# A change to a kernel

A Trainium2 kernel in raw Bass. Each change is traced through the code before it is run; then its result is given, and at the end why.

## The inputs

From the reference program:

~~~python
D_MODEL = 1024
BATCH = 1
SEQ = 512
DEPTH = 2
HEAD_DIM = 64
N_A_LAYERS = DEPTH // 2
N_B_LAYERS = DEPTH - N_A_LAYERS
MEM_LEN = 256
MEM_HEADS = 4
MEM_W = MEM_HEADS * HEAD_DIM
CONV_W = D_MODEL - MEM_W
CONV_K = 31
NSA_HEADS = (D_MODEL - MEM_W) // HEAD_DIM
NSA_W = NSA_HEADS * HEAD_DIM
NSA_KV_GROUPS = 2
HEADS_PER_GROUP = NSA_HEADS // NSA_KV_GROUPS
CMP_L = 32
CMP_STRIDE = 16
CMP_HID = 256
SEL_L = 64
N_SEL = 16
WIN = 512
Q_BLOCK = 128
D_FF = 4 * D_MODEL
KV_W = 6 * NSA_KV_GROUPS * HEAD_DIM
A_IN_W = 2 * CONV_W + MEM_W
B_IN_W = NSA_W + MEM_W + 3 * NSA_HEADS
DEPTH_2 = 1
RWKV_HEADS = 8
RWKV_WIDTH = RWKV_HEADS * HEAD_DIM
ATT_Q_HEADS = 8
ATT_KV_HEADS = 2
ATT_GROUP = ATT_Q_HEADS // ATT_KV_HEADS
ATT_WIDTH = ATT_Q_HEADS * HEAD_DIM
KV_WIDTH = ATT_KV_HEADS * HEAD_DIM
WINDOW = 128
BLOCK = 128
DECAY_LORA = 32
ICLR_LORA = 32
GATE_LORA = 96
D_FF_2 = 2816
N_BRANCH = 2
RMS_EPS = 1e-6
GN_EPS = 64e-5
ATT_COLS = ATT_WIDTH + 2 * KV_WIDTH
DEPTH_3 = 1
CHUNK = 64
def setup_inputs(seed=0):
    out = dict(first_inputs(seed))
    for name, value in second_inputs(seed + 1).items():
        if name != "x":
            out[name + "_2"] = value
    for name, value in third_inputs(seed + 2).items():
        if name != "x":
            out[name + "_3"] = value
    return out
def setup_inputs(seed=0):
    import zlib
    import numpy as np
    out = dict(_drawn_inputs(seed))
    spreads = {}
    factors = {'b_gate_b': 8.0, 'cmp_pe_k': 3.62, 'b_ada_3': 4.495, 'ssm_d_3': 5.839, 'b_glu_3': 6.192}
    for name, (base, spread) in spreads.items():
        noise = np.random.default_rng([zlib.crc32(name.encode()), seed]).standard_normal(out[name].shape)
        drawn = base * np.exp(spread * noise) if base else spread * noise
        out[name] = __import__('jax').numpy.asarray(drawn.astype(out[name].dtype))
    for name, factor in factors.items():
        out[name] = (out[name] * factor).astype(out[name].dtype)
    return out
~~~

## The kernel

This version passes the check below. Parts that the changes do not touch are left out, as marked.

~~~python
from contextlib import ExitStack
from typing import Callable, NamedTuple
import numpy as np
import concourse.bass as bass
from concourse import mybir
F = mybir.dt.float32
R = mybir.dt.float32r
I32 = mybir.dt.int32
ALU = mybir.AluOpType
ACT = mybir.ActivationFunctionType
AX = mybir.AxisListType
MUL, ADD, SUB, MAX, MIN = ALU.mult, ALU.add, ALU.subtract, ALU.max, ALU.min
# ... lines 13 to 15 left out
        self.sem, self.by, self.n, self.of = sem, by, 0, {}
        self.named = set()
    def up(self, *name):
        self.n += self.by
        if name:
            self.mark(*name)
        return self.sem, self.by
# ... lines 23 to 25 left out
        self.of[name] = self.n
    def at(self, *name):
        return self.sem, (self.of.get(name, 0) if Clock.draft else self.of[name])
    def now(self):
        return self.sem, self.n
# ... lines 31 to 35 left out
    def take(self, *key):
        i, m = self.n, len(self.tiles)
        self.n += 1
        if Clock.draft:
            self.keys.append(key)
            self.slot[key] = self.tiles[i % m]
        assert self.keys[i] == key
        free = (None, 0) if i < m else self.given.get(self.keys[i - m], (None, 0))
        assert Clock.draft or i < m or free[1], self.keys[i - m]
        return self.slot[key], free
    def of(self, *key):
        return self.slot.get(key, self.tiles[0]) if Clock.draft else self.slot[key]
    def give(self, clock, *key):
        up = clock.up(*key)
        self.given[key] = clock.now()
        return up
# ... lines 52 to 56 left out
    def then_inc(self, sem, by):
        return self
# ... lines 59 to 62 left out
    def wait_ge(self, sem, v):
        if v > self.met.get(id(sem), 0):
            self.met[id(sem)] = v
            if self.eng is not None:
                self.eng.wait_ge(sem, v)
    def dma(self, dst, src):
        return IDLE if self.eng is None else self.eng.dma_start(dst, src)
class Pe(Seq):
    def mm(self, out, lhsT, rhs, start, stop):
        if self.eng is None:
            return IDLE
        return self.eng.matmul(out, lhsT, rhs, start=start, stop=stop, skip_group_check=True)
    def tr(self, out, src, ident):
        return IDLE if self.eng is None else self.eng.transpose(out, src, ident)
# ... lines 77 to 80 left out
    def f(self, out, src, func, bias=None, scale=1.0, accum=None):
        if self.eng is None:
            return IDLE
        kw = {} if accum is None else {"accum_out": accum}
        if bias is not None:
            kw["bias"] = bias
        return self.eng.activation(out, src, func, scale=scale, **kw)
class Vec(Seq):
    def tt(self, out, a, b, op):
        return IDLE if self.eng is None else self.eng.tensor_tensor(out, a, b, op)
    def ts(self, out, a, s1, op0, s2=None, op1=None):
        if self.eng is None:
            return IDLE
        if op1 is None:
            return self.eng.tensor_scalar(out, a, s1, None, op0)
        return self.eng.tensor_scalar(out, a, s1, s2, op0, op1)
    def stt(self, out, a, s, b, op0, op1):
        return IDLE if self.eng is None else self.eng.scalar_tensor_tensor(out, a, s, b, op0, op1)
    def red(self, out, src, op, negate=False):
        if self.eng is None:
            return IDLE
        return self.eng.tensor_reduce(out, src, AX.X, op, negate=True) if negate else \
            self.eng.tensor_reduce(out, src, AX.X, op)
    def cp(self, out, src):
        return IDLE if self.eng is None else self.eng.tensor_copy(out, src)
    def recip(self, out, src):
        return IDLE if self.eng is None else self.eng.reciprocal(out, src)
    def set(self, out, v):
        return IDLE if self.eng is None else self.eng.memset(out, v)
# ... lines 110 to 122 left out
    for _ in gen:
# ... lines 124 to 129 left out
class Net:
    NRAW, NSPL = 3, 3
    def __init__(self, nc, ctx, A, out):
# ... lines 133 to 135 left out
        self.P, self.C, self.D, self.G = Clock(sem("pe")), Clock(sem("act")), Clock(sem("dve")), Clock(sem("pool"))
        banks = [ctx.enter_context(nc.psum_tensor(f"bank{i}", [128, 512], F)) for i in range(8)]
        self.ps, self.po = Ring(banks[0:6]), Ring(banks[6:8])
        sb = self.sb
# ... lines 140 to 147 left out
        self.rb = sb("rb", [128, 512])
        self.rounded = sb("rounded", [128, 512], R)
# ... lines 150 to 155 stand in the diff
        self.act_base = -(-nc.sbuf_base // 32) * 32
        self.ah, self.al = sb("ah", [128, 8, 512], R), sb("al", [128, 8, 512], R)
        self.stage_base = -(-nc.sbuf_base // 32) * 32
        self.raw_in = [Clock(sem(f"raw_in{i}"), 16) for i in range(self.NRAW)]
        self.x_in = [Clock(sem(f"x_in{k}"), 16) for k in range(8)]
        self.small_in = {n: Clock(sem(f"in_{n}"), 16) for n in ("cst", "masks", "mem", "w2k", "w2v", "ssm")}
# ... lines 162 to 170 left out
        self.ident, self.ones = c("ident"), c("ones")
        self.loads, self.raw_free, self.split_free, self.ada_at, self.u_before, self.query_load = [], {}, {}, {}, {}, {}
        self.layout()
    def sb(self, name, shape, dt=F, ctx=None):
        self.n += 1
        return (ctx or self.ctx).enter_context(self.nc.sbuf_tensor(f"{name}_{self.n}", shape, dt))
    def tiles_at(self, base, end, shapes, rounded=()):
        out, o = {}, 0
        for n, shape in shapes.items():
            self.n += 1
            out[n] = self.nc.alloc_sbuf_tensor_at(f"{n}_{self.n}", [128, *shape], R if n in rounded else F,
                                                  offset=base + o)
            o += -(-4 * int(np.prod(shape)) // 32) * 32
        assert base + o <= end, base + o - end
        return out
# ... lines 186 to 189 left out
    def c(self, name):
        o, n = CST[name]
        return self.cst[:, o:o + n]
    def p(self, name, j=0, n=1):
        o, _ = PAR[name]
# ... lines 195 to 199 left out
    def load(self, kind, src, kt, nw, after, gain=None):
# ... lines 201 to 205 left out
    def slab(self, W, r0, kt, c0, nw, after=None, gain=None):
        src = W[r0:r0 + kt * 128, c0:c0 + nw].rearrange("(k p) n -> p k n", p=128)
# ... lines 208 to 214 left out
    def barrier(self, e, own, name, banks=False):
# ... lines 216 to 222 left out
        for i, (kind, src, kt, nw, after, gain) in enumerate(self.loads):
# ... lines 224 to 239 left out
        for i, (kind, src, kt, nw, after, gain) in enumerate(self.loads):
# ... lines 241 to 264 left out
    def lin(self, e, name, W, r0, kt, cols, act, ready=None, staggered=True, after=None,
            between=None, gain=None, start=0, behind=None, ahead=None, held=None):
        P = self.P
        per = 2048 // (kt * 128) if kt in (1, 2, 4, 8) else 2
        n = start
        while n < len(cols):
# ... lines 271 to 276 left out
            for turn in ([list(range(m))] if staggered and n == 0 else [[i] for i in range(m)]):
                banks = []
# ... lines 279 to 300 left out
    def lin_opening(self, e, parts, act, high, low, order=range(8)):
        P, rows, slabs = self.P, [], []
# ... lines 303 to 323 left out
    def lin_tok(self, e, name, W, r0, kt, c0, nw, act, nt, ready=None, between=None, gain=None, after=None,
                amid=None):
        P = self.P
        banks = []
# ... lines 328 to 357 left out
        bank, free = self.ps.take(name, "sum")
# ... lines 359 to 364 left out
        bank, free = self.ps.take(name, "sum")
# ... lines 366 to 380 left out
    def root_act(self, a, name, n, d, eps, after, ring=None):
# ... lines 382 to 405 left out
    def running_sum_pe(self, e, name, after, ring=None):
        bank, free = (ring or self.ps).take(name, "sum")
# ... lines 408 to 410 left out
    def roots_pe(self, e, name, after, by_token, ring=None):
# ... lines 412 to 467 left out
    def scaled_dve(self, d, name, x, gain, kt, n, hi, lo, free, bias=None, amid=None):
        D = self.D
# ... lines 470 to 489 left out
    def high_act(self, a, name, kt, n, hi, free, bias=None, amid=None):
# ... lines 491 to 500 left out
    def headnorm_roots_act(self, a, name, src, nt, ready, ss, sq, scale=1.0 / 64, eps=None):
        C = self.C
# ... lines 503 to 509 left out
        a.f(ss[:, :], ss[:, :], ACT.Sqrt, scale=scale, bias=self.c("eps6") if eps is None else eps).then_inc(
            *C.up(name, "root"))
    def headnorm_turned_act(self, a, name, nt, heads, gain, dst):
        for pr in range(heads // 2):
            a.wait_ge(*self.P.at(name, "turned", pr))
            a.f(dst(pr), self.ps.of(name, "turned", pr)[:, 0:128 * nt], ACT.Copy, scale=gain(pr)).then_inc(
# ... lines 516 to 519 left out
    def headnorm_dve(self, d, name, src, nt, heads, ss, sq):
        D = self.D
# ... lines 522 to 526 left out
        d.recip(ss[:, :], ss[:, :]).then_inc(*D.up())
# ... lines 528 to 532 left out
    def headnorm_pe(self, e, name, src, nt, heads):
        for pr in range(heads // 2):
# ... lines 535 to 539 left out
            i.then_inc(*self.P.up(name, "turned", pr))
    NP, NT, NSM = 6, 4, 8
    def attention_tiles(self, sc):
        return dict(p=[self.sb("p", [128, 512], F, sc) for _ in range(self.NP)],
                    pt=[self.sb("pt", [128, 512], F, sc) for _ in range(self.NT - 2)] + self.sq.tiles,
                    st=self.sb("st", [128, self.NSM, 4, 2], F, sc))
    def small_of(self, T, i, n=1):
        t = T["st"][:, i // 2 % self.NSM, :, :]
        return [t[:, c, i % 2:i % 2 + n] for c in range(4)]
    def stream(self, e, bank, n, cols=None):
# ... lines 550 to 558 stand in the diff
                bank, free = self.ps.take(name, "s", i)
                e.wait_ge(*free)
                banks.append(bank)
            if s == 0:
                self.stream(e, banks[0], streams.get(0, 0))
                for r in ready:
                    e.wait_ge(*r)
            for (i, u), bank in zip(pair, banks):
# ... lines 567 to 577 stand in the diff
                    bank, free = self.ps.take(name, "turned", i)
                    e.wait_ge(*free)
                    if i % 2 == 0:
                        self.stream(e, bank, streams.get(s, 0))
# ... lines 582 to 592 left out
            for j in range(len(pair[0][1]["v"]) if pair else 0):
                for i, u in pair:
                    bank, half, qt, first, last, opens, ends = u["o"]
                    o = self.po.of(name, "o", bank)[64 * half:64 * half + 64, 128 * qt:128 * qt + 128]
                    v, w = u["v"][j]
                    end = j == len(u["v"]) - 1
# ... lines 599 to 609 stand in the diff
                nm, sm, rc, es = self.small_of(T, i)
                a.wait_ge(*self.D.at(name, "max", i))
                if i >= self.NP:
                    a.wait_ge(*self.P.at(name, "turned", i - self.NP))
                a.f(T["p"][i % self.NP][:, 0:nk], self.ps.of(name, "s", i)[:, 0:nk], ACT.Exp, bias=nm,
                    accum=sm).then_inc(*self.ps.give(C, name, "s", i))
                if units[i].get("sink") is not None:
                    a.f(es, units[i]["sink"], ACT.Exp, bias=nm, scale=-1.0).then_inc(*C.up(name, "sink", i))
            i = 2 * s - 3
            if 0 <= i < len(units):
                w, nb = min(128, units[i]["nk"]), -(-units[i]["nk"] // 128)
                a.wait_ge(*self.P.at(name, "turned", i))
                if i >= self.NT:
# ... lines 623 to 636 stand in the diff
                if i < len(units):
                    u = units[i]
                    nm = self.small_of(T, i)[0]
# ... lines 640 to 642 left out
                    d.red(nm, self.ps.of(name, "s", i)[:, 0:u["nk"]], MAX, negate=True).then_inc(
                        *(D.up(name, "max", i) if u.get("sink") is None else D.up()))
                    if u.get("sink") is not None:
                        d.wait_ge(*D.now())
                        d.tt(nm, nm, u["sink"], MIN).then_inc(*D.up(name, "max", i))
            i = 2 * s - 4
            if 0 <= i < len(units):
# ... lines 650 to 653 left out
                d.cp(T["pt"][i % self.NT][0:w, 0:128 * nb], self.ps.of(name, "turned", i)[0:w, 0:128 * nb]).then_inc(
                    *self.ps.give(D, name, "turned", i))
            i = 2 * s - 2
            if 0 <= i < len(units):
                u = units[i]
                nm, sm, rc, es = self.small_of(T, i, 2)
                d.wait_ge(*self.C.at(name, "s", i + 1))
                if u.get("sink") is not None:
                    d.wait_ge(*self.C.at(name, "sink", i + 1))
                    d.tt(sm, sm, es, ADD).then_inc(*D.up())
                    d.wait_ge(*D.now())
                if u.get("guard"):
                    d.ts(sm, sm, 1e-30, MAX).then_inc(*D.up())
                    d.wait_ge(*D.now())
                d.recip(rc, sm).then_inc(*D.up())
                d.wait_ge(*D.now())
                for i in (i, i + 1):
                    u, rc = units[i], self.small_of(T, i)[2]
                    p = T["p"][i % self.NP][:, 0:u["nk"]]
                    if u["scale"] is None:
# ... lines 674 to 680 stand in the diff
        sb = self.sb
        with ExitStack() as s0:
            self.mk = [sb("mk", [128, 2, 256], F, s0) for _ in range(2)]
            self.mv = [sb("mv", [128, 2, 256], F, s0) for _ in range(2)]
            with ExitStack() as s1:
# ... lines 686 to 698 left out
                with ExitStack() as s2:
                    self.mem_at = dict(p=[sb("p", [128, 256], F, s2) for _ in range(self.NP)],
                                       pt=[sb("pt", [128, 256], F, s2) for _ in range(self.NT - 2)] + self.sq.tiles,
                                       st=st)
            self.mlp1_t = [self.mlp_tiles(s0), self.mlp_tiles(s0)]
# ... lines 704 to 715 stand in the diff
                with ExitStack() as s2:
                    self.bq, self.gf = sb("qt", [128, 4, 1024], F, s2), sb("gf", [128, 512], F, s2)
                    self.kss = sb("ss", [128, 16], F, s2)
# ... lines 719 to 724 stand in the diff
    def norm_tiles(self, nt, heads, sc):
        w = heads * 64
        return (self.sb("ss", [128, nt * heads], F, sc),
                [self.sb("hsq", [128, w], F, sc) for _ in range(2 if w <= 512 else 1)])
# ... lines 729 to 752 left out
    def mem_units(self, l, qm, h0, pair0):
        units = []
        for h, qt in self.head_pairs(4):
            hs = slice(64 * (h % 2), 64 * (h % 2) + 64)
            units.append(dict(
                q=qm[hs, h // 2, 128 * qt:128 * qt + 128], k=self.mk[l][hs, h // 2, :], nk=256, masks=[],
                scale=None, v=[(self.mv[l][:, j, 64 * h:64 * h + 64], 128) for j in range(2)],
# ... lines 760 to 764 left out
    def conv_pe(self, e, j, h):
        P, C, D = self.P, self.C, self.D
        banks = []
# ... lines 768 to 773 left out
        for r in range(8):
            for i in range(4):
                rows, c0 = slice(32 * i, 32 * i + 32), 256 * h + 4 * r
# ... lines 777 to 781 left out
        bank, free = self.ps.take("cv", j)
# ... lines 783 to 814 left out
    def opening_gates(self, e, W, scaled):
        bank, free = self.po.take("xin", "opening")
# ... lines 817 to 819 left out
        self.lin(e, "gate0", W, 0, 8, [768 + 128 * n for n in range(2)], self.xact, scaled,
                 between=lambda n: self.roots_pe(e, "n0", "xin", True, self.po))
    def conformer_pe(self, e):
        P, C, D = self.P, self.C, self.D
# ... lines 824 to 880 left out
        P, C, D = self.P, self.C, self.D
# ... lines 882 to 989 left out
        P, C, D = self.P, self.C, self.D
# ... lines 991 to 1086 left out
    def residual_dve(self, d, name, scale, nxt=None, squares=True):
# ... lines 1088 to 1098 left out
        n, part = i // 3, i % 3
# ... lines 1100 to 1105 left out
        bank, free = self.ps.take("ada", n)
# ... lines 1107 to 1112 left out
        D = self.D
        i, self.ada_d = self.ada_d, self.ada_d + 1
        n, part = i // 3, i % 3
# ... lines 1116 to 1138 left out
    def mlp_pe(self, e, name, gate, up, down, nt, T, ada, between=None, opening=None, last=None):
        normed = lambda k: self.D.at(f"n{name}", k)
        groups = self.mlp_groups(nt)
        def first(g):
            for p0 in range(0, len(groups[g]), 2):
# ... lines 1144 to 1147 left out
                for kind, W in (("gate", gate), ("value", up)):
                    if W is not None:
                        later = (lambda: [normed(7)]) if g or (gate and p0) else None
                        cols = [W[1] + 128 * c for c in groups[g][p0:p0 + 2]]
                        self.lin(e, (name, kind, g, p0), W[0], 0, 8, cols, self.xact, normed,
                                 between=None if g or p0 or (gate and kind == "value") else between, after=later)
# ... lines 1154 to 1193 left out
        P, C, D = self.P, self.C, self.D
# ... lines 1195 to 1212 left out
        P, C, D = self.P, self.C, self.D
# ... lines 1214 to 1236 left out
    def mlp_act(self, a, name, gated, nt, T, rooted, squares, nxt, extra=None):
# ... lines 1238 to 1248 left out
    def mlp_dve(self, d, name, gated, nt, T, add, rooted, squares, ada, nxt, turns=None, amid=None):
        P, C, D = self.P, self.C, self.D
# ... lines 1251 to 1310 left out
    def hidden_pe(self, e, name, v, W1):
        P, T, banks = self.P, self.cmp_t, []
# ... lines 1313 to 1316 left out
        for k0 in (0, 8):
# ... lines 1318 to 1320 left out
            e.wait_ge(*self.D.at(name, "blocks"))
            for m in range(2):
# ... lines 1323 to 1325 left out
                i.then_inc(*(P.up(name, "hid", m) if k0 else P.up()))
            self.raw_free[r] = P.now()
    def compressed_pe(self, e, name, v):
        P, C, T = self.P, self.C, self.cmp_t
        bank, free = self.ps.take(name, "cmp")
# ... lines 1331 to 1340 stand in the diff
        bank, free = self.ps.take("cmpk", "keys")
        e.wait_ge(*free)
        e.wait_ge(*D.at("cmpk", "cmp"))
        for g in range(2):
            i = e.tr(bank[:, 32 * g:32 * g + 31], self.cmp_t["kc"][0:31, g, :, :].rearrange("p u d -> p (u d)"),
# ... lines 1346 to 1357 left out
        C, kb = self.C, self.cmp_t["kb"]
# ... lines 1359 to 1362 left out
            a.f(kb[64:128, g, 0:511], bank[64:128, 1:512], ACT.Copy).then_inc(*self.ps.give(C, name, "turned", g))
# ... lines 1364 to 1370 stand in the diff
        a.wait_ge(*P.at("cmpk", "cmp"))
        a.f(self.cmp_t["sq"][0:31, :], self.ps.of("cmpk", "cmp")[0:31, 0:128], ACT.Square).then_inc(*C.up("cmpk", "sq"))
        ss = self.sm[0:31, 0:2]
        a.wait_ge(*D.at("cmpk", "ss"))
        a.f(ss, ss, ACT.Sqrt, scale=1.0 / 64, bias=self.c("eps6")[0:31, :]).then_inc(*C.up("cmpk", "root"))
    def keys_act(self, a):
        P, C = self.P, self.C
        a.wait_ge(*P.at("cmpk", "keys"))
        src = self.ps.of("cmpk", "keys")[:, 0:64].rearrange("p (g n) -> p g n", g=2)[:, :, 0:31]
        a.f(self.kcT[:, :, :], src, ACT.Copy, scale=self.p("k_norm_g0")).then_inc(*self.ps.give(C, "cmpk", "keys"))
        for i, dst in enumerate((self.ksT, self.kwT)):
            for g in range(2):
                a.wait_ge(*P.at("kk", "turned", i, g))
                a.f(dst[:, g, :], self.ps.of("kk", "turned", i, g)[:, :], ACT.Copy,
                    scale=self.p(f"k_norm_g{i + 1}")).then_inc(*self.ps.give(C, "kk", "turned", i, g))
    def blocks_dve(self, d, name, v, pe):
        T = self.cmp_t
# ... lines 1388 to 1393 left out
    def compressed_key_dve(self, d):
        C, D, T = self.C, self.D, self.cmp_t
        bank, ss = self.ps.of("cmpk", "cmp"), self.sm[0:31, 0:2]
        d.wait_ge(*C.at("cmpk", "sq"))
        d.red(ss, T["sq"][0:31, :].rearrange("p (g d) -> p g d", g=2), ADD).then_inc(*D.up("cmpk", "ss"))
        d.wait_ge(*C.at("cmpk", "root"))
        d.recip(ss, ss).then_inc(*D.up())
        d.wait_ge(*D.now())
        for g in range(2):
            for u in range(2):
                t = d.ts(T["kc"][0:31, g, u, :], bank[0:31, 64 * g:64 * g + 64], self.sm[0:31, g:g + 1], MUL)
                t.then_inc(*(D.up() if (g, u) != (1, 1) else self.ps.give(D, "cmpk", "cmp")))
    def nsa_units(self):
        units = []
        for pr in range(6):
            for qi in range(4):
# ... lines 1410 to 1428 stand in the diff
    GAINED = (256, 512)
    def gained_dve(self, d, c0):
        i = self.query_load.get(c0, 0)
# ... lines 1432 to 1436 left out
    def nsa_pe(self, e):
        P, C, D, A = self.P, self.C, self.D, self.A
# ... lines 1439 to 1467 left out
        bank, free = self.ps.take("bgate", "turned")
        e.wait_ge(*free)
        e.wait_ge(*C.at("bgate", "sigmoid"))
        for t in range(4):
# ... lines 1472 to 1480 stand in the diff
        self.barrier(e, P, "nsa")
    def nsa_act(self, a):
        P, C, D, A, T = self.P, self.C, self.D, self.A, self.cmp_t
        for n, w, W2 in (("w2k", T["w2"][0], A["cmp_w2_k"]), ("w2v", T["w2"][1], A["cmp_w2_v"])):
            a.dma(w[:, :, :], W2.rearrange("(k p) n -> p k n", p=128)).then_inc(*self.small_in[n].up("w2"))
        a.wait_ge(*D.at("nkv", "rt"))
        def columns(name, dst):
            for t in range(4):
                a.wait_ge(*P.at(name, t))
                a.f(dst(t), self.ps.of(name, t)[:, 0:256], ACT.Copy, scale=self.rt[:, t:t + 1]).then_inc(
# ... lines 1491 to 1510 left out
        a.wait_ge(*D.at("cmpk", "blocks"))
        self.blocks_in_act(a, "cmpv")
        a.wait_ge(*D.at("kk", "ss", 3))
        a.f(self.kss[:, :], self.kss[:, :], ACT.Sqrt, scale=1.0 / 64, bias=self.c("eps6")).then_inc(*C.up("kk", "root"))
# ... lines 1515 to 1518 left out
        self.hidden_act(a, "cmpv", 1)
        queries(512)
        self.keys_act(a)
        roots(0)
# ... lines 1523 to 1530 stand in the diff
        a.f(self.gf[:, :], self.gf[:, :], ACT.Sigmoid, bias=self.p("b_gate_b")).then_inc(*C.up("bgate", "sigmoid"))
        self.warm(a, ACT.Exp)
        self.headnorm_turned_act(a, "q1", 4, 4, lambda pr: self.p("b_q_norm_g"), lambda pr: self.bqT[:, 4 + pr, :])
        a.wait_ge(*P.at("bgate", "turned"))
        src = self.ps.of("bgate", "turned")[:, :].rearrange("p (t c) -> p t c", t=4)[:, :, 92:128]
        a.f(self.gts[:, :, :], src, ACT.Copy).then_inc(*self.ps.give(C, "bgate", "turned"))
# ... lines 1537 to 1548 stand in the diff
            d.wait_ge(*C.at("kk", "sq", t))
            d.red(self.kss[:, 4 * t:4 * t + 4], self.sq.tiles[t % 2][:, 0:256].rearrange("p (h d) -> p h d", d=64),
                  ADD).then_inc(*D.up("kk", "ss", t))
        self.blocks_dve(d, "cmpv", 1, "pe_v")
        self.gained_dve(d, 256)
        d.wait_ge(*C.at("kk", "root"))
        d.recip(self.kss[:, :], self.kss[:, :]).then_inc(*D.up())
# ... lines 1556 to 1569 left out
        for pr in (2, 3):
            d.wait_ge(*P.at("q1", "turned", pr))
            d.ts(self.bqm[:, pr - 2, :], self.ps.of("q1", "turned", pr)[:, :], self.p("mem_q_norm_g1"), MUL).then_inc(
                *self.ps.give(D, "q1", "turned", pr))
        d.wait_ge(*C.at("bgate", "turned"))
        d.ts(self.gv[:, :], self.gts[:, 0, :], self.c("rowok"), MUL).then_inc(*D.up())
        self.barrier(d, D, "bq")
        def out(d, pr):
# ... lines 1578 to 1584 stand in the diff
    RWKV_SLOT = 1
    def layout2(self):
        end = 229344
        R = self.stage_base
        mix = self.tiles_at(R, end, dict(
# ... lines 1590 to 1598 left out
        at = self.act_tiles(dict(**{f"p{i}": [512] for i in range(self.NP)},
                                 **{f"pt{i}": [512] for i in range(self.NT)}, st=[self.NSM, 4, 2]))
# ... lines 1601 to 1603 left out
        blocks = self.act_tiles(dict(D=[16, 64], DT=[16, 64], UV=[16, 128], c=[4, 256], a=[4, 256], kk=[4, 256],
                                     Pi=[4, 256]))
        half, full = [16, 64], [16, 128]
# ... lines 1607 to 1623 left out
        return dict(gr=[t["gr"] if x is None else x for x in both or (None, None)], both=both is not None, first=first,
                    hi=[t["yh0"], t["yh1"]], lo=[t["yl0"], t["yl1"]])
# ... lines 1626 to 1662 left out
        for _ in range(n):
            if next(gen, 0) == 0:
                return
    def swa_units(self):
        units, kT, at = [], self.swa_k, self.m2["at"]
        for h, qi in self.head_pairs(8):
            g, s = h // 4, slice(64 * (h % 2), 64 * (h % 2) + 64)
            j0 = max(qi - 1, 0)
            nk = 128 * (qi + 1 - j0)
            masks = [(self.causalR, nk - 128, 128)] + ([(self.prevR, 0, 128)] if qi else [])
            units.append(dict(
                q=self.swa_t["qT"][s, h // 2, 128 * qi:128 * qi + 128], k=kT[s, g, 128 * j0:128 * (qi + 1)],
                nk=nk, masks=masks, scale=None, sink=self.swa_t["ns"][:, h:h + 1],
# ... lines 1676 to 1678 left out
    def mixer2_pe(self, e):
        P, C, D, A, m = self.P, self.C, self.D, self.A, self.m2
        W, normed = A["w_in_2"][0], lambda k: D.at("nmix2", k)
        self.lin(e, "shift", W, 0, 8, [128 * n for n in range(14)], self.xact, normed,
                 between=self.roots_once(e, "nmix2", "ffn1", True))
        for c0, n in ((0, 512), (512, 256)):
            self.lin_tok(e, f"at{c0}", W, 0, 8, 1696 + c0, n, self.xact_t, 4, normed)
        def heads(n):
# ... lines 1687 to 1716 left out
    def mixer2_act(self, a):
        P, C, D, A, m = self.P, self.C, self.D, self.A, self.m2
        self.roots_act(a, "nmix2", True)
        for c0, n in ((0, 512), (512, 256)):
            for t in range(4):
                a.wait_ge(*P.at(f"at{c0}", t))
                a.f(m["at"][:, t, c0:c0 + n], self.ps.of(f"at{c0}", t)[:, 0:n], ACT.Copy,
                    scale=self.rt[:, t:t + 1]).then_inc(*self.ps.give(C, f"at{c0}", t))
        def heads(n):
# ... lines 1726 to 1740 left out
            for g in range(2 if n == 10 else 0):
                a.wait_ge(*P.at("swk", "turned", g))
                a.f(self.swa_k[:, g, :], self.ps.of("swk", "turned", g)[:, :], ACT.Copy,
                    scale=self.p("attn_k_norm")).then_inc(*self.ps.give(C, "swk", "turned", g))
# ... lines 1745 to 1762 left out
    def gates_act(self, a, name, gates, between=None, rooted=False):
# ... lines 1764 to 1777 left out
        P, C, D, m = self.P, self.C, self.D, self.m2
# ... lines 1779 to 1820 left out
        for _ in range(8):
# ... lines 1822 to 1831 left out
        at, rwc = self.load("const", self.A["rwc"].rearrange("p (k n) -> p k n", k=1), 1, NRWC, None)
# ... lines 1833 to 1850 left out
        b, free = self.ps.take("wkv", q, "ss")
# ... lines 1852 to 1870 left out
    def high_of_branch_act(self, a, name, T, br, src, tiles=range(4)):
        for k in tiles:
            a.f(T["hi"][br][:, k, :], src[:, k, :], ACT.Copy).then_inc(*self.C.up(name, "hi part", br, k))
    def low_of_branch_dve(self, d, name, T, br, src, tiles=range(4)):
# ... lines 1875 to 1883 left out
    def merge_pe(self, e, name, T, Ws, after, between=None):
        for i, (half, br) in enumerate(self.merge_order(T)):
# ... lines 1886 to 1902 left out
        for i, (half, br, n) in enumerate(order):
# ... lines 1904 to 1912 left out
        D, i = self.D, 0
        for half, br in self.merge_order(T):
# ... lines 1915 to 1952 left out
    def half(h):
        return slice(64 * h, 64 * h + 64)
# ... lines 1955 to 1990 left out
        at = lambda o, n, m: self.macc[:, o:o + n * m].rearrange("p (a b) -> p a b", b=m)
# ... lines 1992 to 2006 left out
        P, name, n = self.P, T["name"], T["n"]
# ... lines 2008 to 2010 left out
        bank = self.po.of(name, "sums")
# ... lines 2012 to 2021 left out
    def norm_squares_act(self, a, T, behind=None):
# ... lines 2023 to 2032 left out
        bank, free = self.ps.take(name, "token sums")
# ... lines 2034 to 2038 left out
        bank, free = ring.take(T["name"], "factor", i)
# ... lines 2040 to 2056 left out
        P, D, name, n = self.P, self.D, T["name"], T["n"]
# ... lines 2058 to 2061 left out
        bank = self.ps.of(name, "token sums")[:, 0:128].rearrange("p (c i) -> p c i", i=32)[:, :, 0:n]
# ... lines 2063 to 2083 left out
        D, w, g, D1 = self.D, self.fin["w"], self.p("final_norm", 0, 8), 1.0 / 1024
# ... lines 2085 to 2093 left out
        D, C, T = self.D, self.C, self.fin
# ... lines 2095 to 2115 left out
    def table_zero_act(self, a, name, part=slice(0, 4)):
# ... lines 2117 to 2126 left out
        D, T, name = self.D, self.fin, "nmix3"
# ... lines 2128 to 2149 left out
        D, w, D1 = self.D, self.ln1["w"], 1.0 / 1024
# ... lines 2151 to 2168 left out
        bank, free = self.ps.take("nffn3", "means")
# ... lines 2170 to 2175 left out
        bank = self.ps.of("nffn3", "means")
# ... lines 2177 to 2180 left out
        D, C, T = self.D, self.C, self.ln1
# ... lines 2182 to 2184 left out
        v, q, w, nm = (t[:, i, :] for i in range(4))
# ... lines 2186 to 3210 left out
class WkvDve:
# ... lines 3212 to 3298 left out
    def heads(self, q):
# ... lines 3300 to 3381 left out
    def post(self, p, late=4):
# ... lines 3383 to 3399 left out
        for h in range(2):
            d.tt(ys[:, h:8:2, :], y[h], mu[:, h:8:2].unsqueeze(2).to_broadcast([128, 4, 64]), ADD).then_inc(
# ... lines 3402 to 3407 left out
        d.red(mu, s[:, :].rearrange("p (h d) -> p h d", d=64), ADD).then_inc(
# ... lines 3409 to 3412 left out
        d.recip(mu, mu).then_inc(*D.up())
# ... lines 3414 to 3431 left out
def _constants():
# ... lines 3433 to 3443 left out
    t = 128 * np.arange(4)[None, :, None] + i[:, None, None]
# ... lines 3445 to 3450 stand in the diff
    s, u = i[:, None] % 64, i[None, :]
# ... lines 3452 to 3520 left out
PAR, NPAR = _place(list(_PARW.items()))
# ... lines 3522 to 3527 left out
def program(nc, A, out):
    with ExitStack() as ctx:
# ... lines 3530 to 3541 left out
        def _(e):
            net.tensor(Pe(e))
        @block.scalar
        def _(e):
            net.scalar(Act(e))
        @block.vector
        def _(e):
            net.vector(Vec(e))
        @block.gpsimd
        def _(e):
            net.gpsimd(Vec(e))
        @block.sync
        def _(e):
# ... lines 3555 to 3584 left out
~~~

## The check

Each version is built for the chip and then run in the instruction-level simulator with its race detector on. The run must end, and the outputs must be finite and agree with the reference within bounds. A version can fail by a data race, a semaphore race, a deadlock, NaN or inf, wrong values, a read of memory that it has not written, or a refusal by the build. The simulator fills memory that was never written with NaN and refuses most reads of bytes that still belong to an earlier tile.

## Change 1, to the kernel above

~~~diff
--- before.py
+++ after.py
@@ -150,6 +150,7 @@
         self.identR, self.causalR, self.prevR = (self.rounded[:, 128 * i:128 * i + 128] for i in range(3))
         self.cmpR = [self.rounded[:, 384 + 32 * i:416 + 32 * i] for i in range(4)]
         self.sm, self.wkv_rn = sb("sm", [128, 64]), sb("rn", [128, 32])
+        self.scr_base = -(-nc.sbuf_base // 32) * 32
         self.scr = Ring([sb(f"scr{i}", [128, 512]) for i in range(3)])
         self.sq = Ring([sb(f"sq{i}", [128, 512]) for i in range(2)])
         self.mods, self.mc, self.macc = sb("mods", [128, 48]), sb("mc", [128, 8]), sb("macc", [128, 512])
@@ -550,9 +551,69 @@
         for _ in range(n):
             i = e.mm(bank[:, :], self.identR, self.rounded[:, :] if cols is None else cols, True, True)
         return i if n else None
-    def attention_pe(self, e, name, units, T, ready, streams={}):
+    def blocks_scores_pe(self, e, name, qi):
+        P, banks = self.P, []
+        for u in range(2):
+            bank, free = self.ps.take(name, "cs", qi, u)
+            e.wait_ge(*free)
+            banks.append(bank)
+        for pr in range(6):
+            for u, bank in enumerate(banks):
+                half = slice(64 * u, 64 * u + 64)
+                e.mm(bank[:, 32 * pr:32 * pr + 31], self.bqT[half, pr, 128 * qi:128 * qi + 128],
+                     self.kcT[half, pr // 3, :], pr == 0, False)
+    def blocks_masks_pe(self, e, name, qi):
+        for u in range(2):
+            bank = self.ps.of(name, "cs", qi, u)[:, 0:192].rearrange("p (r n) -> p r n", r=6)
+            mask = self.cmpR[qi].unsqueeze(1).to_broadcast([128, 6, 32])
+            e.mm(bank, self.identR, mask, False, True).then_inc(*self.P.up(name, "cs", qi, u))
+    def blocks_turned_pe(self, e, name, qi):
+        bank, free = self.ps.take(name, "cs turned", qi)
+        e.wait_ge(*free)
+        e.wait_ge(*self.D.at(name, "cs p", qi))
+        for t in range(3):
+            i = e.tr(bank[:, 128 * t:128 * t + 128], self.cmp_p[qi % 2][:, 128 * t:128 * t + 128], self.ident)
+        i.then_inc(*self.P.up(name, "cs turned", qi))
+    def blocks_exp_act(self, a, name, qi):
+        a.wait_ge(*self.D.at(name, "cs", qi, 1))
+        a.f(self.cmp_e[:, :, :, :], self.cmp_e[:, :, :, :], ACT.Exp).then_inc(*self.C.up(name, "cs exp", qi))
+    def blocks_turned_act(self, a, name, qi):
+        a.wait_ge(*self.P.at(name, "cs turned", qi))
+        a.f(self.cmp_pT[:, :, 128 * qi:128 * qi + 128],
+            self.ps.of(name, "cs turned", qi)[:, 0:384].rearrange("p (t n) -> p t n", t=3), ACT.Copy).then_inc(
+            *self.ps.give(self.C, name, "cs turned", qi))
+    def blocks_max_dve(self, d, name, qi):
+        D = self.D
+        for u in range(2):
+            bank = self.ps.of(name, "cs", qi, u)[:, 0:192].rearrange("p (r n) -> p r n", r=6)
+            nm = self.cmp_s[:, 0, u, :]
+            d.wait_ge(*self.P.at(name, "cs", qi, u))
+            d.red(nm, bank, MAX, negate=True).then_inc(*D.up())
+            d.wait_ge(*D.now())
+            d.tt(self.cmp_e[:, u, :, :], bank, nm.unsqueeze(2).to_broadcast([128, 6, 32]), ADD).then_inc(
+                *self.ps.give(D, name, "cs", qi, u))
+    def blocks_norm_dve(self, d, name, qi):
+        D = self.D
+        ce, sm, rc = self.cmp_e[:, :, :, :], self.cmp_s[:, 1, :, :], self.cmp_s[:, 2, :, :]
+        gates = (self.gv[:, :] if qi == 0 else self.gts[:, qi, :]).rearrange("p (r u b) -> p u r b", u=2, b=3)
+        d.wait_ge(*self.C.at(name, "cs exp", qi))
+        d.red(sm, ce, ADD).then_inc(*D.up())
+        d.wait_ge(*D.now())
+        d.ts(sm, sm, 1e-30, MAX).then_inc(*D.up())
+        d.wait_ge(*D.now())
+        d.recip(rc, sm).then_inc(*D.up())
+        d.wait_ge(*D.now())
+        d.tt(rc, rc, gates[:, :, :, 0], MUL).then_inc(*D.up())
+        d.wait_ge(*D.now())
+        if qi > 1:
+            d.wait_ge(*self.P.at(name, "cs turned", qi - 2))
+        for u in range(2):
+            p = self.cmp_p[qi % 2][:, :].rearrange("p (r u n) -> p u r n", u=2, n=32)[:, u, :, :]
+            t = d.tt(p, ce[:, u, :, :], rc[:, u, :].unsqueeze(2).to_broadcast([128, 6, 32]), MUL)
+            t.then_inc(*(D.up(name, "cs p", qi) if u else D.up()))
+    def attention_pe(self, e, name, units, T, ready, streams={}, blocks=0, lag=0):
         P = self.P
-        for s in range(len(units) // 2 + 3):
+        for s in range(len(units) // 2 + 3 + lag):
             pair = [(i, units[i]) for i in (2 * s, 2 * s + 1) if i < len(units)]
             banks = []
             for i, u in pair:
@@ -567,11 +628,22 @@
                 t = e.mm(bank[:, 0:u["nk"]], u["q"], u["k"], True, not u["masks"])
                 if not u["masks"]:
                     t.then_inc(*P.up(name, "s", i))
+            if 1 <= s <= blocks:
+                self.blocks_scores_pe(e, name, s - 1)
+            i = 2 * s - 7
+            if 0 <= i < len(units) and units[i].get("tail") and units[i]["o"][6]:
+                e.wait_ge(*self.C.at(name, "cs turned", 3))
+                e.mm(self.po.of(name, "o", units[i]["o"][0])[:, :], *units[i]["tail"], False, True).then_inc(
+                    *P.up(name, "o", units[i]["o"][0]))
             for (i, u), bank in zip(pair, banks):
                 for m, (rhs, c0, n) in enumerate(u["masks"]):
                     t = e.mm(bank[:, c0:c0 + n], self.identR, rhs, False, m == len(u["masks"]) - 1)
                 if u["masks"]:
                     t.then_inc(*P.up(name, "s", i))
+            if 1 <= s <= blocks:
+                self.blocks_masks_pe(e, name, s - 1)
+            if 3 <= s < 3 + blocks:
+                self.blocks_turned_pe(e, name, s - 3)
             for i in (2 * s - 4, 2 * s - 3):
                 if 0 <= i < len(units):
                     p, nk = T["p"][i % self.NP], units[i]["nk"]
@@ -599,11 +671,13 @@
                     t = e.mm(o, v, T["pt"][i % self.NT][0:w, 128 * j:128 * j + 128], first and j == 0, last and end)
                     if end:
                         t.then_inc(*P.up(name, "v", i))
-                        if ends:
+                        if ends and not u.get("tail"):
                             P.mark(name, "o", bank)
-    def attention_act(self, a, name, units, T, out):
+    def attention_act(self, a, name, units, T, out, blocks=0, lag=0):
         C = self.C
-        for s in range(len(units) // 2 + 3):
+        for s in range(len(units) // 2 + 3 + lag):
+            if 2 <= s < 2 + blocks:
+                self.blocks_exp_act(a, name, s - 2)
             pair = [i for i in (2 * s - 2, 2 * s - 1) if 0 <= i < len(units)]
             for i in pair:
                 nk = units[i]["nk"]
@@ -623,14 +697,16 @@
                     a.wait_ge(*self.P.at(name, "v", i - self.NT))
                 a.f(T["pt"][i % self.NT][0:w, 0:128 * nb], self.ps.of(name, "turned", i)[0:w, 0:128 * nb],
                     ACT.Copy).then_inc(*self.ps.give(C, name, "turned", i))
-            i = 2 * s - 5
+            if 3 <= s < 3 + blocks:
+                self.blocks_turned_act(a, name, s - 3)
+            i = 2 * s - 5 - 2 * lag
             if 0 <= i < len(units) and units[i]["o"][6]:
                 pair = units[i]["o"][0]
                 a.wait_ge(*self.P.at(name, "o", pair))
                 out(a, pair, self.po.of(name, "o", pair))
-    def attention_dve(self, d, name, units, T, out=None, between=None):
+    def attention_dve(self, d, name, units, T, out=None, between=None, blocks=0, lag=0):
         D = self.D
-        for s in range(len(units) // 2 + 3):
+        for s in range(len(units) // 2 + 3 + lag):
             if between:
                 between()
             for i in (2 * s, 2 * s + 1):
@@ -674,7 +750,11 @@
                         d.ts(p, p, rc, MUL).then_inc(*D.up(name, "p", i))
                     else:
                         d.ts(p, p, rc, MUL, u["scale"], MUL).then_inc(*D.up(name, "p", i))
-            i = 2 * s - 5
+            if 2 <= s < 2 + blocks:
+                self.blocks_norm_dve(d, name, s - 2)
+            if 1 <= s <= blocks:
+                self.blocks_max_dve(d, name, s - 1)
+            i = 2 * s - 5 - 2 * lag
             if out and 0 <= i < len(units) and units[i]["o"][6]:
                 out(d, units[i]["o"][0])
     def layout(self):
@@ -704,12 +784,12 @@
             with ExitStack() as s1:
                 self.kvt = sb("kvt", [128, 4, 768], F, s1)
                 self.ksT, self.kwT = sb("ksT", [128, 2, 512], F, s1), sb("kwT", [128, 2, 512], F, s1)
-                self.kcT, self.vcm = sb("kcT", [128, 2, 31], F, s1), sb("vcm", [128, 128], F, s1)
+                self.kcT, self.vcm = sb("kcT", [128, 2, 31], F, s1), sb("vcm", [128, 2, 128], F, s1)
                 with ExitStack() as s2:
                     self.cmp_t = dict(
                         kb=sb("kb", [128, 2, 512], F, s2), kc=sb("kc", [128, 2, 2, 64], F, s2),
                         sq=sb("csq", [128, 128], F, s2), bx=[sb("bx", [128, 16, 2, 31], F, s2) for _ in range(2)],
-                        h1=[sb("h1", [128, 2, 62], F, s2) for _ in range(2)],
+                        h1=[sb("h1", [128, 2, 64], F, s2) for _ in range(2)],
                         w2=[sb("w2", [128, 2, 64], F, s2) for _ in range(2)])
                 self.bqT, self.bqm = sb("qT", [128, 6, 512], F, s1), sb("qm", [128, 2, 512], F, s1)
                 self.gts, self.gv = sb("gts", [128, 4, 36], F, s1), sb("gv", [128, 36], F, s1)
@@ -719,6 +799,10 @@
                     self.bss = [sb("ss", [128, 32], F, s2) for _ in range(2)]
                 with ExitStack() as s2:
                     self.nsa_at = self.attention_tiles(s2)
+                    self.cmp_e = sb("ce", [128, 2, 6, 32], F, s2)
+                    self.cmp_p = [sb("cp", [128, 384], F, s2) for _ in range(2)]
+                    self.cmp_s = sb("cs", [128, 3, 2, 6], F, s2)
+                    self.cmp_pT = self.tiles_at(self.scr_base, self.scr_base + 6144, dict(cT=[3, 512]))["cT"]
         self.layout2()
         self.layout3()
         self.chain()
@@ -1331,10 +1415,14 @@
         e.wait_ge(*free)
         e.wait_ge(*C.at(name, "hid", 1))
         e.wait_ge(*self.small_in["w2v" if v else "w2k"].at("w2"))
-        for g in range(2):
-            for k in range(2):
-                i = e.mm(bank[0:31, 64 * g:64 * g + 64], T["h1"][v][:, k, 31 * g:31 * g + 31], T["w2"][v][:, k, :],
-                         k == 0, k == 1)
+        if v:
+            e.wait_ge(*self.D.at("hidden pad"))
+        for j in range(4 if v else 1):
+            rows, n = slice(32 * j, 32 * j + (32 if v else 31)), 32 if v else 31
+            for g in range(2):
+                for k in range(2):
+                    i = e.mm(bank[rows, 64 * g:64 * g + 64], T["h1"][v][:, k, 31 * g:31 * g + n],
+                             T["w2"][v][:, k, :], k == 0, k == 1)
         i.then_inc(*P.up(name, "cmp"))
     def keys_pe(self, e):
         P, D = self.P, self.D
@@ -1364,7 +1452,7 @@
     def hidden_act(self, a, name, v):
         for m in range(2):
             a.wait_ge(*self.P.at(name, "hid", m))
-            a.f(self.cmp_t["h1"][v][:, m, :], self.ps.of(name, "hid", m)[:, 0:62], ACT.Gelu_apprx_tanh).then_inc(
+            a.f(self.cmp_t["h1"][v][:, m, 0:62], self.ps.of(name, "hid", m)[:, 0:62], ACT.Gelu_apprx_tanh).then_inc(
                 *self.ps.give(self.C, name, "hid", m))
     def compressed_key_act(self, a):
         P, C, D = self.P, self.C, self.D
@@ -1410,19 +1498,16 @@
                 nk, heads = 128 * (qi + 1), (2 * pr, 2 * pr + 1)
                 half = lambda h: slice(64 * (h % 2), 64 * (h % 2) + 64)
                 query = lambda h: self.bqT[half(h), pr, 128 * qi:128 * qi + 128]
-                g, gc = pr // 3, self.gv if qi == 0 else self.gts[:, qi, :]
-                for h in heads:
-                    units.append(dict(
-                        q=query(h), k=self.kcT[half(h), g, :], nk=31, masks=[(self.cmpR[qi], 0, 32)], guard=True,
-                        scale=gc[:, 3 * h:3 * h + 1], v=[(self.vcm[0:31, 64 * g:64 * g + 64], 31)],
-                        o=(pr, h % 2, qi, True, False, h % 2 == 0 and qi == 0, False)))
+                g, rows = pr // 3, slice(64 * (pr % 2), 64 * (pr % 2) + 64)
                 for part, (kT, vc) in enumerate(((self.ksT, 384), (self.kwT, 640))):
                     for h in heads:
                         units.append(dict(
                             q=query(h), k=kT[half(h), g, 0:nk], nk=nk, masks=[(self.causalR, 128 * qi, 128)],
                             guard=True, scale=self.gts[:, qi, 3 * h + part + 1:3 * h + part + 2],
                             v=[(self.kvt[:, j, vc + 64 * g:vc + 64 * g + 64], 128) for j in range(qi + 1)],
-                            o=(pr, h % 2, qi, False, part == 1, False, part == 1 and h % 2 == 1 and qi == 3)))
+                            o=(pr, h % 2, qi, part == qi == 0, False, part == qi == h % 2 == 0,
+                               part == 1 and h % 2 == 1 and qi == 3),
+                            tail=(self.vcm[rows, g, :], self.cmp_pT[rows, pr // 2, :])))
         return units + self.mem_units(1, self.bqm, 12, 6)
     def query_half(self, i):
         return dict(nt=4, ss=self.bss[i], sq=self.sq.tiles), lambda t: self.bq[:, t, 512 * i:512 * i + 512]
@@ -1472,9 +1557,9 @@
             i = e.tr(bank[:, 128 * t:128 * t + 128], self.gf[:, 128 * t:128 * t + 128], self.ident)
         i.then_inc(*P.up("bgate", "turned"))
         self.barrier(e, P, "bq")
-        streams = {0: 6, 2: 8, **{s: 2 for s in range(3, 72, 3)}}
+        streams = {0: 6, 2: 8, **{s: 2 for s in range(7, 50) if (s - 2) % 8 < 4}}
         self.attention_pe(e, "nsa", self.nsa_units(), self.nsa_at, [C.at("q1", "turned", 1), D.at("q1", "turned", 3)],
-                          streams)
+                          streams, 4, 1)
         self.lin(e, "out1", A["w_out"][1], 0, 8, [128 * n for n in range(8)], self.xact,
                  lambda k: D.at("nsa", "o", k), held=lambda n: [D.at("nsa", "p", 16)] if n else [])
         P.mark("used", "out1")
@@ -1523,8 +1608,10 @@
         queries(768)
         roots(1)
         a.wait_ge(*P.at("cmpv", "cmp"))
-        a.f(self.vcm[0:31, :], self.ps.of("cmpv", "cmp")[0:31, 0:128], ACT.Copy).then_inc(
-            *self.ps.give(C, "cmpv", "cmp"))
+        src = self.ps.of("cmpv", "cmp")[:, 0:128].rearrange("p (g d) -> p g d", g=2)
+        for w in range(2):
+            t = a.f(self.vcm[:, :, 64 * w:64 * w + 64], src, ACT.Copy, scale=self.c(f"rows{w}"))
+            t.then_inc(*(self.ps.give(C, "cmpv", "cmp") if w else C.up()))
         self.headnorm_turned_act(a, "q0", 4, 8, lambda pr: self.p("b_q_norm_g"), lambda pr: self.bqT[:, pr, :])
         self.warm(a, ACT.Sigmoid)
         a.wait_ge(*D.at("bgate", "rooted"))
@@ -1537,12 +1624,13 @@
         self.barrier(a, C, "bq")
         def out(a, pr, bank):
             a.f(self.ah[:, pr, :], bank[:, :], ACT.Copy).then_inc(*C.up("nsa", "o", pr))
-        self.attention_act(a, "nsa", self.nsa_units(), self.nsa_at, out)
+        self.attention_act(a, "nsa", self.nsa_units(), self.nsa_at, out, 4, 1)
         self.tiles_act(a, "out1", self.after_nsa)
         self.barrier(a, C, "nsa")
     def nsa_dve(self, d):
         P, C, D = self.P, self.C, self.D
         d.set(self.sm[:, 60:61], 64e-6).then_inc(*D.up("eps of queries"))
+        d.set(self.cmp_t["h1"][1][:, :, 62:64], 0.0).then_inc(*D.up("hidden pad"))
         self.roots_dve(d, "nkv", False)
         self.blocks_dve(d, "cmpk", 0, "pe_k")
         for t in range(4):
@@ -1578,7 +1666,7 @@
             d.wait_ge(*C.at("nsa", "o", pr))
             d.tt(self.al[:, pr, :], self.po.of("nsa", "o", pr)[:, :], self.ah[:, pr, :].bitcast(F), SUB).then_inc(
                 *self.po.give(D, "nsa", "o", pr))
-        self.attention_dve(d, "nsa", self.nsa_units(), self.nsa_at, out)
+        self.attention_dve(d, "nsa", self.nsa_units(), self.nsa_at, out, None, 4, 1)
         D.mark("out1", "rb free")
         self.residual_dve(d, "out1", lambda n: 1.0, self.after_nsa)
         self.barrier(d, D, "nsa")
@@ -3445,6 +3533,7 @@
     c["cmpmask"] = np.where(16 * np.arange(32)[None, None, :] + 31 <= t, 0.0, -1e30).reshape(128, 128)
     c["e32"] = (q % 32 == k[:, :32])
     c["rowok"] = (i[:, None] >= 31)
+    c["rows0"], c["rows1"] = (i[:, None] % 64 < 32), (i[:, None] % 64 >= 32)
     c["eps6"] = np.full((128, 1), 1e-6)
     c["eps5"] = np.full((128, 1), 1e-5)
     c["epsg"] = np.full((128, 1), 64e-5)
~~~

### Trace

1. Hunks in order.
 - `scr_base` is recorded before the three `scr` tiles.
 - New `blocks_*` methods for PE, ACT and DVE. Keys are `"cs"` (two banks per qi), `"cs turned"` (one bank per qi), `"cs exp"` and `"cs p"`. Tiles are `cmp_e`, `cmp_p[2]`, `cmp_s` and `cmp_pT`.
 - `attention_pe`, `attention_act` and `attention_dve` gain `blocks` and `lag`, and PE gains a tail matmul into the `po` bank.
 - Layout: `vcm` becomes [128,2,128] and `h1` becomes [128,2,64]. The new tiles sit after `nsa_at`, and `cmp_pT` is laid over `scr`.
 - `compressed_pe` writes four row blocks for v; `hidden_act` writes columns 0:62.
 - `nsa_units` drops the compressed units and adds `tail`; the streams table changes.
 - `vcm` is written twice, with scales `rows0` and `rows1`; `"hidden pad"` is a memset; calls pass `4, 1`; two constants are added.

2. Score banks. `blocks_scores_pe` writes columns 32·pr to 32·pr+30 with start only at pr 0. Is column 31 of each group ever unwritten? The start matmul clears the written bits of the whole 2 KiB bank on the quadrants written (the Trainium skill, PSUM page). `blocks_masks_pe` then covers all 192 columns without start, so it adds on 31 columns of each group and overwrites the 32nd. That column has 16·31+31 = 527, above every t, so it holds -1e30. u=0 and u=1 use different row halves but different banks. Closed by the mask's `[128, 6, 32]` output.

3. Head order. `cmp_p` is laid out `(r u n)`, so head h=2r+u sits at 32h. Three transposes put head h at rows 32·(h%4) of block h//4. The tail takes rows 64·(pr%2), block pr//2, which are heads 2pr and 2pr+1. `vcm` columns 64w are nonzero only where row%64 lies in half w, so output partitions 64u.. receive head u. Gates `(r u b)` match index 3h+b. For qi 0 and t<31, every exponent is exp(0)=1, the sum is 32, and `gv` zeroes the row. The arithmetic agrees.

4. Value padding. For g=1, `31 * g:31 * g + 32` reads columns 31 to 62. Who writes column 62? `d.set(...[:, :, 62:64], 0.0)` does, and PE waits on `"hidden pad"`. For g=0, row 31 takes g=1's first hidden value, which is finite; its probability is zero, since column 31 is masked or the row is gated to zero. Closed.

5. New tiles. `cmp_e` is written whole by the two `tt` calls (u=0,1) before exp, `cmp_p` is written whole by two strided products, and `cmp_pT` is written for all four qi before the tail's wait on `"cs turned", 3`. `cmp_pT` needs 3·512·4 = 6144 bytes, exactly the three `scr` tiles. Use of `scr` in omitted lines during this stage cannot be checked. The SBUF total cannot be formed from the printed lines.

6. PSUM ring. `self.ps` is `Ring(banks[0:6])`. Take number n waits for the release of take n-6: `self.given.get(self.keys[i - m], ...)`. Each step takes the pair's two `"s"` banks, then two `"cs"` banks (s 1 to 4), one `"cs turned"` (s 3 to 6), then two `"turned"` (units 2s-4 and 2s-3). Numbering from the stage's first take:
 - s=0: 0 s0, 1 s1.
 - s=1: 2 s2, 3 s3, 4 cs0a, 5 cs0b.
 - s=2: 6 s4, 7 s5, 8 cs1a, 9 cs1b, 10 turned0, 11 turned1.
 - s=3: 12 s6, 13 s7, 14 cs2a, 15 cs2b, 16 cs-turned0, 17 turned2, 18 turned3.

7. Does step 2 go through? Takes 6 and 7 need s0 and s1, released by the exps of ACT step 1. Takes 8 and 9 need s2 and s3, released by ACT step 2 before it reaches its wait on turned 1. ACT step 2 opens with `blocks_exp_act` for qi 0, which needs DVE's step 1 `blocks_max_dve`; that follows PE's step 1 masks. Takes 10 and 11 need cs0a and cs0b, released by the same DVE call. Step 2 passes.

8. Step 3. Takes 12 and 13 need s4 and s5, which ACT releases in step 3 (`(2 * s - 2, 2 * s - 1)` gives 4, 5). Takes 14 and 15 need cs1a and cs1b, released by DVE step 2. Take 16 needs turned0, copied by DVE in step 2 (`i = 2 * s - 4`). Take 17 needs turned1, copied by ACT in step 2 (`i = 2 * s - 3`). Take 18, turned3, needs take 12, which is s6, from the very same step: seven takes on six banks.

9. Who releases s6? Only ACT: `accum=sm).then_inc(*self.ps.give(C, name, "s", i))`. Its pair contains unit 6 at s=4. Before ACT reaches s=4 it must finish s=3, where i = 2·3-3 = 3 and `a.wait_ge(*self.P.at(name, "turned", i))` waits for turned 3. PE gives that increment only after take 18's `e.wait_ge(*free)`. So PE waits for ACT's exp of unit 6, and ACT waits for PE's turned 3. Could the wait be met early? `"turned", 3` is a new increment on P, later than anything PE has issued, and s6's release is a later count on C than ACT has issued.

10. Count check on the earlier pattern: without blocks, the takes are s4 4, s5 5, turned0 6, turned1 7, s6 8, s7 9, turned2 10, turned3 11. Turned3 then needs s5, which ACT releases in step 3 before its turned 3 wait, so that pattern has no cycle. The added `"cs"` pair and `"cs turned"` bank in step 3 close one. Step 4 has the same seven takes and would have the same cycle (turned5 on s8).

11. Can DVE break it? DVE's step 3 needs turned 2, which PE produces, and it does not release any `"s"` bank. In step 4 it needs turned 4 and stops. Nothing else gives `"s", 6`.

12. Remaining places. The tail at i=2s-7 and the output at 2s-5-2·lag agree on the extra step: for each, the ending unit's handling is shifted by one with `lag` 1. The tail lies far beyond step 3 and is never reached.

13. Weighing: the cycle between PE take 18 and ACT's wait on turned 3 depends only on program order and six banks, so it is met on every schedule, before any wrong value could be compared. The unseen `scr` users and the space total are merely possible concerns. The forecast is a deadlock in step 3 of the NSA attention.

Verdict before the run: it deadlocks (chance of passing: 4 in 100).

### Result

The version deadlocked.

~~~text
DeadlockException: Deadlock detected!
simulate(): machine quiescent with 40 timeline(s) still parked — deadlock:
  core 0 I-18815: parked on SemWait { wait: SyncWait { sync_type: semaphore, id: 100, ant_name: Some("pe"), wait_mode: sem_ge_imm, wait_value: Some(343), wait_reg: None }, receive_overhead_ns: 8 }
  core 0 I-21941: parked on SemWait { wait: SyncWait { sync_type: semaphore, id: 100, ant_name: Some("pe"), wait_mode: sem_ge_imm, wait_value: Some(346), wait_reg: None }, receive_overhead_ns: 7 }
[cut]
~~~

## Trying a fix

Trace steps 8 and 9 found it. The cut message names only semaphore "pe"; 343 is likely `"turned", 3`, and 346, three increments later, `"s", 8`. No step may take seven banks, so the `"cs"` pairs and `"cs turned"` banks need alternate steps.

~~~diff
--- before.py
+++ after.py
@@ -629,6 +629,6 @@
                 if not u["masks"]:
                     t.then_inc(*P.up(name, "s", i))
-            if 1 <= s <= blocks:
-                self.blocks_scores_pe(e, name, s - 1)
+            if s % 2 and s < 2 * blocks:
+                self.blocks_scores_pe(e, name, s // 2)
             i = 2 * s - 7
             if 0 <= i < len(units) and units[i].get("tail") and units[i]["o"][6]:
@@ -641,8 +641,8 @@
                 if u["masks"]:
                     t.then_inc(*P.up(name, "s", i))
-            if 1 <= s <= blocks:
-                self.blocks_masks_pe(e, name, s - 1)
-            if 3 <= s < 3 + blocks:
-                self.blocks_turned_pe(e, name, s - 3)
+            if s % 2 and s < 2 * blocks:
+                self.blocks_masks_pe(e, name, s // 2)
+            if s % 2 == 0 and 4 <= s < 4 + 2 * blocks:
+                self.blocks_turned_pe(e, name, s // 2 - 2)
             for i in (2 * s - 4, 2 * s - 3):
                 if 0 <= i < len(units):
@@ -677,6 +677,6 @@
         C = self.C
         for s in range(len(units) // 2 + 3 + lag):
-            if 2 <= s < 2 + blocks:
-                self.blocks_exp_act(a, name, s - 2)
+            if s % 2 == 0 and 2 <= s <= 2 * blocks:
+                self.blocks_exp_act(a, name, s // 2 - 1)
             pair = [i for i in (2 * s - 2, 2 * s - 1) if 0 <= i < len(units)]
             for i in pair:
@@ -698,6 +698,6 @@
                 a.f(T["pt"][i % self.NT][0:w, 0:128 * nb], self.ps.of(name, "turned", i)[0:w, 0:128 * nb],
                     ACT.Copy).then_inc(*self.ps.give(C, name, "turned", i))
-            if 3 <= s < 3 + blocks:
-                self.blocks_turned_act(a, name, s - 3)
+            if s % 2 == 0 and 4 <= s < 4 + 2 * blocks:
+                self.blocks_turned_act(a, name, s // 2 - 2)
             i = 2 * s - 5 - 2 * lag
             if 0 <= i < len(units) and units[i]["o"][6]:
@@ -751,8 +751,8 @@
                     else:
                         d.ts(p, p, rc, MUL, u["scale"], MUL).then_inc(*D.up(name, "p", i))
-            if 2 <= s < 2 + blocks:
-                self.blocks_norm_dve(d, name, s - 2)
-            if 1 <= s <= blocks:
-                self.blocks_max_dve(d, name, s - 1)
+            if s % 2 == 0 and 2 <= s <= 2 * blocks:
+                self.blocks_norm_dve(d, name, s // 2 - 1)
+            if s % 2 and s < 2 * blocks:
+                self.blocks_max_dve(d, name, s // 2)
             i = 2 * s - 5 - 2 * lag
             if out and 0 <= i < len(units) and units[i]["o"][6]:
~~~

Scores fall in steps 1, 3, 5, 7 and their transposes in steps 4, 6, 8, 10. Odd steps then take at most six banks and even ones five, so no take needs a score bank of its own step. The last `"cs turned"` copy is in ACT step 10, before PE's first tail in step 11. The norm still precedes the next write of `cmp_e`. The risk left is a hidden fault in the padding, or in the tail or the `scr` overlay, which the deadlock kept from running. Chance of passing: 80 in 100.

The patched version passed the check.

The run confirms that spreading the blocks cures the cycle and shows no hidden fault; the patched version was not run on a chip. The patch gives up blocks in consecutive steps: they now span steps 1 to 10, and the last `"cs turned"` copy comes one step before PE's first tail. "No step may take seven banks" is too wide: what deadlocks is a take whose bank ACT frees only after waiting on that take.

## Why change 1 failed

The rule is in the code: `take` makes PE wait for the release of the take six earlier, and ACT runs its trips in order. Before the change four takes a step kept every reused bank in ACT's reach, since turned 3 reused s5, freed in s=3 before ACT's wait. A chip would hang as well, since both waits are emitted semaphore waits; not run.

The trace in hindsight. The forecast was right. Steps 8 and 9 decided it. The counts of steps 6, 7, 8 and 10 hold.

Step 11 is false at "In step 4 it needs turned 4 and stops": DVE's s=4 first runs `for i in (2 * s, 2 * s + 1)`, so it stops on score 8. The cycle is unaffected.

Step 5 rightly left `scr` users and the space total open. The patched version keeps that overlay and layout. Its build closes the doubt about the space total, and its run closes the one about `scr` users, in the simulator only.

To carry over. When a change adds takes to a shared bank ring inside a software-pipelined loop, number the takes trip by trip and check that each take's predecessor, one ring length back, is released before the releasing engine needs that take's result, or anything issued after that take, directly or through another engine.
